# A change to a kernel

A Trainium2 kernel in raw Bass. Each change is traced through the code before it is run; then its result is given, and at the end why.

## The inputs

From the reference program:

~~~python
D_MODEL = 1024
BATCH = 1
SEQ = 256
DEPTH = 2
N_A = DEPTH // 2
N_B = DEPTH - N_A
N_DENSE = (DEPTH + 1) // 2
N_MOE = DEPTH // 2
GLA_HEADS = 4
GLA_DK = D_MODEL // 2 // GLA_HEADS
GLA_DV = D_MODEL // GLA_HEADS
GLA_QK = GLA_HEADS * GLA_DK
GLA_V = GLA_HEADS * GLA_DV
GLA_GATE_RANK = 16
GLA_GATE_NORM = 16.0
GLA_CHUNK = 64
GLA_IN = 2 * GLA_QK + GLA_V + GLA_GATE_RANK + GLA_V
SB_HEADS = 8
SB_HEAD_DIM = D_MODEL // SB_HEADS
SB_BLOCK = 128
FFN_DIM = 2816
N_EXPERTS = 8
TOP_K = 2
EXPERT_DIM = 3584
RMS_EPS = 1e-6
DEPTH_2 = 1
HEAD_DIM = 64
A_HEADS = D_MODEL // 128
B_HEADS = D_MODEL // 256
C_HEADS = D_MODEL // 256
A_DIM = A_HEADS * HEAD_DIM
B_DIM = B_HEADS * HEAD_DIM
C_DIM = C_HEADS * HEAD_DIM
D_MIX = A_DIM + B_DIM + C_DIM
IN_SPLITS = (A_DIM, A_DIM, A_DIM, A_HEADS, 2 * B_DIM, B_DIM, B_HEADS, B_HEADS, B_DIM, C_DIM, C_DIM, C_DIM, C_DIM)
IN_WIDTH = 3 * A_DIM + A_HEADS + 4 * B_DIM + 2 * B_HEADS + 4 * C_DIM
Q_BLOCK = 128
MLSTM_CHUNK = 64
EPS = 1e-6
def setup_inputs(seed=0):
    out = dict(first_inputs(seed))
    for name, value in second_inputs(seed + 1).items():
        if name != "x":
            out[name + "_2"] = value
    return out
def setup_inputs(seed=0):
    import zlib
    import numpy as np
    out = dict(_drawn_inputs(seed))
    spreads = {}
    factors = {'norm_mix_g_2': 2.69,
     'a_q_g_2': 4.95,
     'a_k_g_2': 6.463,
     'out_g_2': 3.938,
     'norm_ffn_g_2': 4.613,
     'ffn_conv_b_2': 4.601}
    for name, (base, spread) in spreads.items():
        noise = np.random.default_rng([zlib.crc32(name.encode()), seed]).standard_normal(out[name].shape)
        drawn = base * np.exp(spread * noise) if base else spread * noise
        out[name] = __import__('jax').numpy.asarray(drawn.astype(out[name].dtype))
    for name, factor in factors.items():
        out[name] = (out[name] * factor).astype(out[name].dtype)
    return out
~~~

## The kernel

This version passes the check below. Parts that the changes do not touch are left out, as marked.

~~~python
def build(nc, IN, out):
    import concourse.bass as bass
    from concourse import mybir
    from contextlib import ExitStack
    F32, F32R, I32 = mybir.dt.float32, mybir.dt.float32r, mybir.dt.int32
    ACT, ALU, AX = mybir.ActivationFunctionType, mybir.AluOpType, mybir.AxisListType
    P = 128
    _, S, D = IN["x"].shape
    TT = S // P
    KD = D // P
    EPS = 1e-6
    NEG = -1e30
    F1 = IN["ffn_w_gate"].shape[2]
    F2 = IN["w_down_2"].shape[1]
    _, NE, _, FE = IN["moe_w_gate"].shape
# ... lines 16 to 25 left out
    EJ = 512
    NEJ = FE // EJ
# ... lines 28 to 41 left out
    with ctx:
        def sb(name, shape, dt=F32):
            return ctx.enter_context(nc.sbuf_tensor(name, shape, dt))
        sems = {}
        def sg(name):
            if name not in sems:
                sems[name] = ctx.enter_context(nc.semaphore(name))
            return sems[name]
# ... lines 50 to 84 left out
        bank = [ctx.enter_context(nc.psum_tensor(f"bank{b}", [P, 512], F32)) for b in range(8)]
        ar_at = [0]
        def ar_reset(at=0):
# ... lines 88 to 95 left out
        at = [0, 0, 0]
# ... lines 97 to 238 left out
        def see(eng, label):
            b, n = turns[label]
            eng.wait_ge(full[b], n + 1)
            return bank[b]
# ... lines 243 to 338 left out
        class Hi(Split):
            def one(self, i):
# ... lines 341 to 346 left out
                nc.scalar.activation(wh[:, i % NW, :], raw[:, i % NR, :], ACT.Copy).then_inc(hi_ready[ph], 1)
# ... lines 348 to 355 left out
        for j in range(NEJ):
# ... lines 357 to 359 left out
        uorder += [("d", NEJ - 1, 0), ("d", NEJ - 1, 1)]
        UC = len(uorder)
# ... lines 362 to 427 left out
        xg = ar(KD * P).rearrange("p (k s) -> p k s", k=KD)
        xgh, xgl = xTh[:, :, 0:P], xTl[:, :, 0:P]
# ... lines 430 to 480 left out
        def _(sp):
# ... lines 482 to 490 left out
            def load_expert(c, e):
                kind, j, k = uorder[c % UC]
                ee = e + c // UC
                to, arrived = moe_raw(c)
                if kind == "d":
# ... lines 496 to 498 left out
                else:
                    src = IN["moe_w_gate" if kind == "g" else "moe_w_up"][0, bass.ds(ee, 1), k * (D // 2):(k + 1) * (D // 2),
# ... lines 501 to 682 left out
        def _(act):
# ... lines 684 to 686 left out
            def split_x(blocks, src=xT, written=None, to=xTh):
                for i, (lab, ix) in enumerate(blocks):
# ... lines 689 to 692 left out
                    A(V.activation(to[ix], src[ix], ACT.Copy), "xh_ready")
# ... lines 694 to 719 left out
            def query(b):
                A(V.activation(g["Q"][:, b * 512:(b + 1) * 512], see(act, ("q", b))[:, :], ACT.Copy, scale=GDK ** -0.5),
                  frees=("q", b))
                hi.upto(pos["q", b] + NW)
            def key(b):
                A(V.activation(g["K"][:, b * 512:(b + 1) * 512], see(act, ("k", b))[:, :], ACT.Copy), frees=("k", b))
# ... lines 726 to 738 left out
            def value(c, t):
                A(V.activation(gv[:, t, c * 512:(c + 1) * 512], see(act, ("v", c, t))[:, :], ACT.Copy), frees=("v", c, t))
# ... lines 741 to 752 left out
            value(0, 0)
            value(0, 1)
            value(1, 0)
            for t in range(TT):
                squares(t, 0)
            value(1, 1)
# ... lines 759 to 769 left out
            def ffn(f, conv):
                for j in range(NJ1):
# ... lines 772 to 781 left out
                        last_tap(0, gp)
                        hi.upto(min(pos[f, j, "g"] + NW, len(pieces) - 1))
                        gone(act, (f, j, "g"))
                        A(V.activation(f_sg[:, j % 2, :], f_cu[:, j % 2, 0:512], ACT.Silu), "silu_" + f)
                        last_tap(1, see(act, (f, j, "u")))
                    else:
                        if j >= 2:
                            act.wait_ge(sg("act_" + f), j - 1)
                        A(V.activation(f_sg[:, j % 2, :], gp[:, :], ACT.Silu), frees=(f, j, "g"))
                    hi.upto(min(pos[f, j, "g"] + NW, len(pieces) - 1))
                    act.wait_ge(sg("act_" + f), j + 1)
                    A(V.activation(acth[:, j % 2, :], f_act[:, j % 2, :], ACT.Copy), "acth_" + f)
                hi.upto(min(pos[f, NJ1 - 1, "d"] + NW - 1, len(pieces) - 1))
            split_x(quarters("n1"))
            hi.upto(pos[("wo", 1), 1] + NW)
            ffn("f1", False)
            norm(lambda t: [("f1", "acc", t, 0), ("f1", "acc", t, 1)])
            split_x(quarters("n2"), written="kv_x")
            hi.upto(pos["sk", 1])
            def value(c, t):
                A(V.activation(sv[:, t, c * 512:(c + 1) * 512], see(act, ("sv", c, t))[:, :], ACT.Copy), frees=("sv", c, t))
            for t in range(TT):
                value(0, t)
            hi.upto(pos[("sv", 0), 1] + NW)
            for b in range(4):
                A(V.activation(skT[:, 2 * b:2 * b + 2, :].rearrange("p h s -> p (h s)"), see(act, ("sk", b))[:, :], ACT.Copy),
                  frees=("sk", b))
                hi.upto(pos["sk", b] + NW)
            for t in range(TT):
                value(1, t)
                split_x(quarters("n2")[2 * t:2 * t + 2], xq)
            hi.upto(pos["sq", 3])
            def decays(hp):
                h2 = slice(2 * hp, 2 * hp + 2)
                for hd in (2 * hp, 2 * hp + 1):
                    A(V.activation(sE[:, hd, :], see(act, ("z", hd))[:, 0:384], ACT.Abs))
                A(V.activation(sE[:, h2, :], sE[:, h2, :], ACT.Exp, scale=-1.0))
            def logs(hp):
                h2 = slice(2 * hp, 2 * hp + 2)
                A(V.activation(sE[:, h2, :], sE[:, h2, :], ACT.Ln, bias=c_one), "sb_ln")
            for b in range(4):
                A(V.activation(sqT[:, 2 * b:2 * b + 2, :].rearrange("p h s -> p (h s)"), see(act, ("sq", b))[:, :],
                               ACT.Copy, scale=float(P) ** -0.5), frees=("sq", b))
                if b < 3:
                    hi.upto(pos["sq", b] + NW)
                if b:
                    decays(b - 1)
                if b == 2:
                    for hp in range(2):
                        logs(hp)
            decays(3)
            for hp in range(2, 4):
                logs(hp)
            for hd in range(SH):
                A(V.activation(sU[:, hd, :], see(act, ("stay", hd))[:, 0:384], ACT.Exp), frees=("stay", hd))
            split_x(head_pairs)
            hi.upto(pos["sq", 3] + NW)
            def moe_hi(at, c):
                s = (M0 + c) % NW
                src, arrived = moe_raw(c)
                act.wait_ge(arrived, at(16 * (PC // NRX), 16 * (c // NRX + 1)))
                if c >= NW:
                    act.wait_ge(sg("moe_used"), at(PC, c - NW + 1))
                V.activation(wh[:, s, :], src, ACT.Copy).then_inc(sg("hi_moe"), 1)
            def at_first(a, b):
                return b
            for c in range(2):
                released(act, N_PRE - NW + c)
                moe_hi(at_first, c)
            norm(lambda t: [("swo", 0, t), ("swo", 1, t)])
            for c in range(2, NW):
                released(act, N_PRE - NW + c)
                moe_hi(at_first, c)
            act.wait_ge(sg("rt_max"), 1)
# ... lines 856 to 866 stand in the diff
                        n = NEJ * i + j
                        act.wait_ge(sg("moe_Tfull"), at(2 * NEJ, n + 1))
                        V.activation(eactTh[:, 4 * (n % 2):4 * (n % 2) + 4, :], bank[4][:, :].rearrange("p (k s) -> p k s", k=4),
                                     ACT.Copy).then_inc(sg("moe_actTh"), 1)
                    for q, (kind, j, k) in enumerate(uorder):
                        c = UC * i + q
                        if kind == "g" and k == 1:
                            n = NEJ * i + j
                            act.wait_ge(sg("moe_used"), at(PC, c + 1))
                            act.wait_ge(sg("moe_act"), at(2 * NEJ, n + 1))
                            V.activation(esg[:, n % 2, :], bank[n % 2][:, :], ACT.Silu).then_inc(sg("moe_silu"), 1)
                        tail = (kind, j, k) == ("d", NEJ - 2, 1)
                        if kind == "g" and k == 1 and j >= 1:
                            actT_hi(j - 1)
                        if (kind, j, k) == ("d", NEJ - 2, 0):
                            actT_hi(NEJ - 1)
                        if kind == "d" and j == NEJ - 1:
                            if k == 0:
                                act.wait_ge(sg("moe_yfull"), at(2, i + 1))
                            else:
                                act.wait_ge(sg("moe_used"), at(PC, UC * (i + 1)))
# ... lines 888 to 893 stand in the diff
                            hi.upto(N_PRE + c + NW - PC)
                        if (kind, j, k) == ("g", 4, 1):
# ... lines 896 to 902 stand in the diff
                A(V.activation(junk, h[:, t, :], ACT.Square, accum_out=ssq[:, 2 * t:2 * t + 1]), "ssq_ready")
                act.wait_ge(sg("hg"), t + 1)
                A(V.activation(junk, xn[:, t, :], ACT.Square, accum_out=ssq[:, 2 * t + 1:2 * t + 2]), "ssq_ready")
            split_x(quarters("n4"))
            for c0, n, to in ((C_AV, AD, b_av), (C_BV, BD, b_bv), (C_BO, BD, b_bo), (C_CI, BD, b_ci), (C_CG, BD, b_cg)):
                act.dma_start(to, IN["b_in_2"][0:1, c0:c0 + n].to_broadcast([P, n])).then_inc(sg("tmb_in"), 16)
            hi.upto(pos["ak", 0])
            act.wait_ge(sg("c_pre"), 1)
            A(V.activation(m["Q"], m["Q"], ACT.Silu))
            A(V.activation(m["K"], m["E"], ACT.Sigmoid, scale=-1.0), "c_sig")
            A(V.activation(m["qt"], m["W"], ACT.Exp, scale=-1.0))
            A(V.activation(lbp, lbp, ACT.Exp), "c_lb")
            A(V.activation(m["qt"], m["qt"], ACT.Ln, bias=c_one), "c_ln")
            hi.upto(pos["ak", 1])
            act.wait_ge(sg("c_ls"), 1)
            A(V.activation(m["W"], m["W"], ACT.Exp), "c_exp")
            act.wait_ge(sg("c_mixd"), 1)
            A(V.activation(m["W"], m["W"], ACT.Ln), "c_ln2")
            act.wait_ge(sg("hl_A"), 1)
            def ahead(i):
                for nm in hl_pieces.get(i - 1, []):
                    if nm in pos:
                        hi.upto(pos[nm] + NW)
                if i == 4:
                    act.wait_ge(sg("row_abs"), 1)
                    A(V.activation(cS[0:72, :], cS[0:72, :], ACT.Exp, scale=-1.0))
                    A(V.activation(mS[0:72, :], mS[0:72, :], ACT.Exp, scale=-1.0))
            exps("hl", m, ahead)
            hi.upto(pos[("av",), 1] + NW)
            act.wait_ge(sg("aqk"), 1)
            A(V.activation(rs[:, 0:4 * S], aq.rearrange("p b s -> p (b s)"), ACT.Square))
            A(V.activation(rs[:, 4 * S:8 * S], ak.rearrange("p b s -> p (b s)"), ACT.Square), "qk_sq")
            A(V.activation(cS[0:72, :], cS[0:72, :], ACT.Ln, bias=c_one[0:72, :]))
            A(V.activation(mS[0:72, :], mS[0:72, :], ACT.Ln, bias=c_one[0:72, :]), "row_ln")
            for i in range(4):
                A(V.activation(rs[:, i * 512:(i + 1) * 512], see(act, ("qkss", i))[:, :], ACT.Ln, scale=1.0 / HD, bias=c_eps),
                  frees=("qkss", i))
            for i in range(2):
                A(V.activation(rs[:, i * 4 * S:(i + 1) * 4 * S], rs[:, i * 4 * S:(i + 1) * 4 * S], ACT.Exp, scale=-0.5), "qk_rstd")
            A(V.activation(cg[:, :, :], cg[:, :, :], ACT.Silu))
            for t in range(TT):
                gone(act, ("bvo", t))
            A(V.activation(bog[:, :, :], bog[:, :, :], ACT.Sigmoid), "gates")
            def probs(hd):
                act.wait_ge(sg("s_max"), hd + 1)
                for t in range(TT):
                    sl = sS[:, hd % 3, 0:P] if t == 0 else sS[:, hd % 3, P:3 * P]
                    k = hd * TT + t
                    A(V.activation(sl, sl, ACT.Exp, bias=nmx[:, k:k + 1], accum_out=asum[:, k:k + 1]), "s_exp")
            probs(0)
            for hd in range(AH):
                if hd + 1 < AH:
                    probs(hd + 1)
                if hd == 2:
                    hi.upto(pos[("w2", 1), 1])
                A(V.activation(pTs[:, hd % 2, :], see(act, ("pT", hd))[:, 0:384], ACT.Copy), frees=("pT", hd))
            act.wait_ge(sg("b_pre"), 12)
            A(V.activation(bc[:, :, :], bc[:, :, :], ACT.Silu), "b_act")
            act.wait_ge(sg("o_fox"), 1)
            A(V.activation(osq[:, 0:TT * AD].rearrange("p (t n) -> p t n", t=TT), o_all[:, :, 0:AD], ACT.Square))
            A(V.activation(osq[:, TT * AD:TT * (AD + BD)].rearrange("p (t n) -> p t n", t=TT), o_all[:, :, AD + BD:D], ACT.Square),
              "o_sq")
            mt = see(act, "mT")[:, :].rearrange("p (a t r) -> p a t r", a=2, t=TT)
            A(V.activation(em.rearrange("p (t h) -> p t h", t=TT), mt[:, 0, :, 0:BH], ACT.Exp, scale=-1.0))
            A(V.activation(iT.rearrange("p (t h) -> p t h", t=TT), mt[:, 1, :, 0:BH], ACT.Copy), frees="mT")
            for hd in range(BH):
                gone(act, ("P2", hd))
                for st in range(TT):
                    sl = Dm[:, hd % 2, 0:S] if st == 0 else Dm[:, hd % 2, S:384]
                    A(V.activation(sl, sl, ACT.Exp, bias=iT[:, st * BH + hd:st * BH + hd + 1]), "d_exp")
            split_x(quarters("yy", True)[0:2])
            act.wait_ge(sg("o_lstm"), 1)
            A(V.activation(osq[:, TT * (AD + BD):TT * D].rearrange("p (t n) -> p t n", t=TT), o_all[:, :, AD:AD + BD], ACT.Square),
              "o_sq")
# ... lines 977 to 983 left out
        def _(dve):
# ... lines 985 to 1258 left out
            C(V.tensor_tensor(cmp1, cmp1, cmp2, ALU.add))
            C(V.tensor_reduce(rank, cmp1, AX.X, ALU.add))
            C(V.tensor_scalar(selx, rank, 1.5, None, ALU.is_lt), "rt_sel")
            C(V.tensor_reduce(mx, lg, AX.X, ALU.max))
            C(V.tensor_tensor(ex, lg, bcast(mx, [P, TT, NE]), ALU.subtract), "rt_max")
            pp = see(dve, "pos")[:, 0:TT * NE].rearrange("p (t e) -> p t e", t=TT)
            C(V.scalar_tensor_tensor(lg, pp, 1.0, selx, ALU.add, ALU.mult), frees="pos")
            for k in range(2):
                C(V.tensor_scalar(pm[:, k * NE:(k + 1) * NE, :], lg.rearrange("p t e -> p e t"), -1.0 - P * k, None, ALU.add))
            iota2 = iota[:, :].unsqueeze(1).to_broadcast([P, TT, P])
            def onehot(u, value):
                pmu = pm[:, bass.ds(u, 1), :].rearrange("p a t -> p (a t)")
                V.tensor_tensor(oh, iota2, pmu.unsqueeze(2).to_broadcast([P, TT, P]), ALU.is_equal).then_inc(sg("moe_oh"), 1)
                dve.wait_ge(sg("moe_oh"), value)
            def gates_now(u):
                V.tensor_copy(gnow, gt[:, bass.ds(u, 1), :].rearrange("p a t -> p (a t)")).then_inc(sg("moe_gates"), 1)
            def gather_out(half, b, value):
                dve.wait_ge(sg("moe_xgfull"), value)
                V.tensor_tensor(xg[:, 4 * half:4 * half + 4, :], b[:, :].rearrange("p (k s) -> p k s", k=4),
                                cols("ffn_norm", KD + 4 * half, 4).unsqueeze(2).to_broadcast([P, 4, P]),
                                ALU.mult).then_inc(sg("moe_xg"), 1)
            def xg_lo(half, value):
                hs = slice(4 * half, 4 * half + 4)
                dve.wait_ge(sg("moe_xh"), value)
                V.tensor_tensor(xgl[:, hs, :], xg[:, hs, :], xgh[:, hs, :].bitcast(F32), ALU.subtract).then_inc(sg("moe_xl"), 1)
            onehot(0, 1)
            C(V.tensor_reduce(cmax[0:1, 0:1], see(dve, "cnt")[0:1, 0:NE], AX.X, ALU.max), frees="cnt")
            C(V.tensor_scalar(cmax[0:1, 1:2], cmax[0:1, 0:1], P + 0.5, float(NPAIR), ALU.is_gt, ALU.mult))
            C(V.tensor_copy(more_i[0:1, 0:1], cmax[0:1, 1:2]), "more_ready")
            tick("moe_act")
            tick("moe_act")
            tick("moe_h")
            for half in range(2):
                gather_out(half, bank[7 if half == 0 else 0], half + 1)
            for half in range(2):
                xg_lo(half, half + 1)
            dve.wait_ge(sg("rt_exp"), 1)
            C(V.tensor_tensor(ex, ex, selx, ALU.mult))
            C(V.tensor_reduce(exs, ex, AX.X, ALU.add))
            C(V.reciprocal(exs, exs))
            for k in range(2):
                C(V.tensor_tensor(gt[:, k * NE:(k + 1) * NE, :], ex.rearrange("p t e -> p e t"),
                                  exs.unsqueeze(1).to_broadcast([P, NE, TT]), ALU.mult))
            gates_now(0)
            for c in range(2, NW):
                moe_lo_one(at_first, c)
            def experts(at, more_follow):
                for i in range(2):
                    def actT_lo(j):
                        n = NEJ * i + j
                        ks = slice(4 * (n % 2), 4 * (n % 2) + 4)
                        dve.wait_ge(sg("moe_actTh"), at(2 * NEJ, n + 1))
                        V.tensor_tensor(eactTl[:, ks, :], bank[4][:, :].rearrange("p (k s) -> p k s", k=4),
                                        eactTh[:, ks, :].bitcast(F32), ALU.subtract).then_inc(sg("moe_actTl"), 1)
                    def weights_lo(q):
                        if UC * i + q + NW < PC or more_follow:
                            moe_lo_one(at, UC * i + q + NW)
                    for q, (kind, j, k) in enumerate(uorder[:-2]):
                        if kind == "g" and k == 1 and j >= 1:
                            actT_lo(j - 1)
                        if (kind, j, k) == ("d", NEJ - 2, 0):
                            actT_lo(NEJ - 1)
                        if kind == "u" and k == 1:
                            n = NEJ * i + j
                            dve.wait_ge(sg("moe_used"), at(PC, UC * i + q + 1))
                            dve.wait_ge(sg("moe_silu"), at(2 * NEJ, n + 1))
                            V.tensor_tensor(eact[:, n % 2, :], esg[:, n % 2, :], bank[2 + n % 2][:, :],
                                            ALU.mult).then_inc(sg("moe_act"), 1)
                        weights_lo(q)
                        if not more_follow and UC * i + q + NW >= PC:
                            lo.upto(N_PRE + UC * i + q + NW - PC)
                        if kind == "u" and k == 1 and j == 4:
                            dve.wait_ge(sg("moe_ohfull"), at(2, i + 1))
                            V.tensor_copy(ghot, bank[7][:, S:S + 1]).then_inc(sg("moe_ghot"), 1)
# ... lines 1333 to 1347 stand in the diff
                        hs = h[:, t, half * 512:(half + 1) * 512]
                        V.tensor_tensor(hs, hs, bank[(7, 4, 5, 6)[q]][:, :], ALU.add).then_inc(sg("moe_h"), 1)
                    weights_lo(UC - 2)
                    weights_lo(UC - 1)
            more = pairs(dve, experts)
            dve.wait_ge(sg("fg_in"), 16)
            for t in range(TT):
                dve.wait_ge(sg("moe_h"), more * 8 + (8 * NPAIR + 1 - (TT - 1 - t)))
                C(V.tensor_tensor(xn[:, t, :], h[:, t, :], fgain, ALU.mult), "hg")
            def both_means(t):
                a, b = slice(2 * t, 2 * t + 1), slice(2 * t + 1, 2 * t + 2)
                dve.wait_ge(sg("ssq_ready"), ssqs[0] + 2 * (t + 1))
                C(V.tensor_scalar(ms[:, a], ssq[:, a], 1.0 / D, EPS, ALU.mult, ALU.add))
                C(V.tensor_scalar(ms[:, b], ssq[:, b], 1.0 / D, None, ALU.mult))
                C(V.scalar_tensor_tensor(ms[:, b], ms[:, a], EPS, ms[:, b], ALU.mult, ALU.add), "ms_ready")
            def scale_both(t):
                root()
                C(V.tensor_scalar(xn[:, t, :], xn[:, t, :], rstd[:, 2 * t + 1:2 * t + 2], None, ALU.mult), "xn_ready")
            both_means(0)
            scale_both(0)
            both_means(1)
            ssqs[0] += 2 * TT
            tile_first("n4", [(xT, "norm_mix_g_2", 0)], lambda: scale_both(1))
            for t in range(TT):
                C(V.scalar_tensor_tensor(h[:, t, :], h[:, t, :], rstd[:, 2 * t:2 * t + 1], fgain, ALU.mult, ALU.mult))
            lo.upto(N_PRE + NW - 1)
            dve.wait_ge(sg("mix_zero"), 1)
            def fm_bias(dst, lab, nm, r0):
                C(V.tensor_tensor(dst, see(dve, lab)[:, :].rearrange("p (e s) -> p e s", e=2),
                                  bcast(cols(nm, r0, 2), [P, 2, S]), ALU.add), frees=lab)
            q3 = m["Q"].rearrange("p (e s) -> p e s", e=2)
            f3 = m["E"].rearrange("p (e s) -> p e s", e=2)
            fm_bias(q3, ("cqf", 0), "cqf_b", 0)
            lo.upto(pos["aq", 1])
            fm_bias(f3, ("cqf", 1), "cqf_b", 2)
            lbl = cols("lb_logits_2", 0, 2)
            C(V.tensor_tensor(lbp, lbl, lbl, ALU.subtract))
            C(V.scalar_tensor_tensor(m["W"], m["E"], -1.0, m["E"], ALU.mult, ALU.max), "c_pre")
            dve.wait_ge(sg("c_lb"), 1)
            C(V.reciprocal(lb1, lbp))
            C(V.tensor_tensor(lbp, lbp, lb1, ALU.mult))
            C(V.tensor_tensor(lbp, lbp, lbp, ALU.subtract))
            C(V.tensor_scalar(lbp, lbp, 0.0, None, ALU.max))
            C(V.tensor_scalar(lb1, lbp, -1.0, 1.0, ALU.mult, ALU.add))
            dve.wait_ge(sg("c_ln"), 1)
            C(V.scalar_tensor_tensor(m["A"], m["E"], 0.0, m["qt"], ALU.min, ALU.subtract))
            C(V.tensor_scalar(m["W"], m["A"], -1.0, 80.0, ALU.mult, ALU.min), "c_ls")
            C(V.memset(m["E"], 0.0))
            C(V.memset(m["qt"], 0.0))
            dve.wait_ge(sg("c_exp"), 1)
            for b in range(2):
                bs = slice(b * S, (b + 1) * S)
                C(V.tensor_scalar(m["W"][:, bs], m["W"][:, bs], lbp[:, b:b + 1], lb1[:, b:b + 1], ALU.mult, ALU.add))
                C(V.tensor_scalar(m["K"][:, bs], m["K"][:, bs], lb1[:, b:b + 1], None, ALU.mult))
            tick("c_mixd")
            dve.wait_ge(sg("c_ln2"), 1)
            C(V.tensor_tensor(m["A"], m["A"], m["W"], ALU.add), "hl_A")
            rw = slice(0, 72)
            dve.wait_ge(sg("tmb_in"), 16 * 5)
            for t in range(TT):
                ps = see(dve, ("cig", t))
                C(V.tensor_tensor(ci[:, t, :], ps[:, 0:BD], b_ci, ALU.add), "ci")
                C(V.tensor_tensor(cg[:, t, :], ps[:, BD:2 * BD], b_cg, ALU.add), frees=("cig", t))
            def projections(i):
                for nm in hl_pieces.get(i, []):
                    if nm == "rows":
                        for lab in ("cf", "bi", "bf"):
                            see(dve, lab)
                        C(V.memset(xT[:, 0:5, :], 0.0))
                        for lab, dst, k in (("cf", ncS, 0), ("bi", iF, 1), ("bf", nM, 2)):
                            C(V.tensor_scalar(dst[rw, :], see(dve, lab)[rw, 0:S], vT[rw, 0, R_G + 2 + k:R_G + 3 + k], None, ALU.add),
                              frees=lab)
                        C(V.scalar_tensor_tensor(cS[rw, :], ncS[rw, :], -1.0, ncS[rw, :], ALU.mult, ALU.max))
                        C(V.scalar_tensor_tensor(mS[rw, :], nM[rw, :], -1.0, nM[rw, :], ALU.mult, ALU.max), "row_abs")
# ... lines 1422 to 1529 left out
        def _(pe):
            T = nc.tensor
            def take(label):
# ... lines 1533 to 1535 left out
                return bank[b]
# ... lines 1537 to 1595 left out
            def out_proj(nm, between={}):
                def part(c, t, half):
                    lab, i = (nm, c, t), pos[(nm, c), half]
                    ps = take(lab) if half == 0 else bank[turns[lab][0]]
# ... lines 1600 to 1732 left out
            def ffn(f):
                def down(j):
# ... lines 1735 to 1738 left out
                    for t in range(TT):
                        for half in range(2):
                            lab = (f, "acc", t, half)
                            ps = take(lab) if j == 0 else bank[turns[lab][0]]
# ... lines 1743 to 1768 left out
                gone(pe, ("sk", hd // 2))
                gone(pe, ("sq", hd // 2))
                ps = take(("z", hd))
                T.matmul(ps[:, 0:S], skT[:, hd, 0:P], sqT[:, hd, :], start=True, stop=True)
                done(T.matmul(ps[:, S:384], skT[:, hd, P:S], sqT[:, hd, P:S], start=True, stop=True), ("z", hd))
            def sums(hd):
                pe.wait_ge(sg("sb_keep"), hd + 1)
                ps = take(("stay", hd))
                T.matmul(ps[:, 0:384], ident[:, :], sU[:, hd, :], start=True, stop=False)
                T.matmul(ps[:, 0:P], nafter[:, :], sT[:, hd, 0:P], start=False, stop=False)
                T.matmul(ps[:, P:S], nafter[:, :], sT[:, hd, P:S], start=False, stop=False)
                T.matmul(ps[:, P:S], nones, sT[:, hd, S:384], start=False, stop=False)
                done(T.matmul(ps[:, S:384], nafter[:, :], sT[:, hd, S:384], start=False, stop=True), ("stay", hd))
            for b in range(4):
                fm(("sq", b), b == 0)
                if b:
                    for hd in (2 * b - 2, 2 * b - 1):
                        scores(hd)
            pe.wait_ge(sg("masks2"), 1)
            pe.wait_ge(sg("nones"), 1)
            sums(0)
            for hd in (SH - 2, SH - 1):
                scores(hd)
            for hd in range(1, SH):
                sums(hd)
            for c in range(2):
                for t in range(TT):
                    gone(pe, ("sv", c, t))
            for hp in range(SH // 2):
                ps = take(("so", hp))
                for i in range(2):
                    hd = 2 * hp + i
                    pe.wait_ge(sg("sb_wm"), hd + 1)
                    vs = slice(hd * P, (hd + 1) * P)
                    T.matmul(ps[:, i * S:i * S + P], sv[:, 0, vs], sU[:, hd, 0:P], start=True, stop=True)
                    T.matmul(ps[:, i * S + P:(i + 1) * S], sv[:, 0, vs], sU[:, hd, P:S], start=True, stop=False)
                    ins = T.matmul(ps[:, i * S + P:(i + 1) * S], sv[:, 1, vs], sU[:, hd, S:384], start=False, stop=True)
                done(ins, ("so", hp))
            out_proj("swo")
            norm("n3")
            pe.wait_ge(sg("rt_in"), 16)
            ps = take("lg")
            for t in range(TT):
                x_done("n3", [t])
                for k in range(KD):
                    ins = T.matmul(ps[:, t * NE:(t + 1) * NE], xT[:, k, t * P:(t + 1) * P], wrt[:, k, :],
                                   start=(k == 0), stop=(k == KD - 1))
            done(ins, "lg")
            pe.wait_ge(sg("rt_sel"), 1)
            ps = take("pos")
            T.matmul(ps[:, 0:NE], before3[:, 0, :], selx[:, 0, :], start=True, stop=True)
            T.matmul(ps[:, NE:2 * NE], before3[:, 1, :], selx[:, 0, :], start=True, stop=False)
            done(T.matmul(ps[:, NE:2 * NE], before3[:, 0, :], selx[:, 1, :], start=False, stop=True), "pos")
            ps = take("cnt")
            T.matmul(ps[:, 0:NE], before3[:, 1, :], selx[:, 0, :], start=True, stop=False)
            done(T.matmul(ps[:, 0:NE], before3[:, 1, :], selx[:, 1, :], start=False, stop=True), "cnt")
            for b in range(8):
                pe.wait_ge(freed[b], uses_before_moe[b])
            def gather(half, b):
                for k in range(4):
                    kk = 4 * half + k
                    for t in range(TT):
                        ins = T.matmul(b[:, k * P:(k + 1) * P], xn[:, t, kk * P:(kk + 1) * P], oh[:, t, :],
                                       start=(t == 0), stop=(t == TT - 1))
                ins.then_inc(sg("moe_xgfull"), 1)
            pe.wait_ge(sg("moe_oh"), 1)
            gather(0, bank[7])
            gather(1, bank[0])
            def used(ins):
                ins.then_inc(sg("moe_used"), 1)
            def experts(at, more_follow):
                def here(c, k):
                    moe_split(pe, at, c)
                    return of(wh, M0 + c, k), of(wl, M0 + c, k)
# ... lines 1843 to 1848 stand in the diff
                                ins = mm3(b[:, :], xgh[:, kk, :], xgl[:, kk, :], h_[:, k, :], l_[:, k, :], kk == 0, kk == KD - 1)
                            used(ins)
                    def transposed(j):
                        n = NEJ * i + j
                        pe.wait_ge(sg("moe_act"), at(2 * NEJ, n + 3))
                        for k in range(4):
                            ins = T.transpose(bank[4][:, k * P:(k + 1) * P], eact[:, n % 2, k * P:(k + 1) * P], ident[:, :])
                        ins.then_inc(sg("moe_Tfull"), 1)
                    def down(j, between=None):
                        n = NEJ * i + j
                        pe.wait_ge(sg("moe_actTl"), at(2 * NEJ, n + 1))
                        for part in range(2):
                            if part and between is not None:
                                between()
                            h_, l_ = here(UC * i + upos["d", j, part], 2)
                            for k in range(2):
                                kk = 4 * (n % 2) + 2 * part + k
                                for half in range(2):
                                    hs = slice(half * 512, (half + 1) * 512)
                                    ins = mm3(bank[5 + half][:, :], eactTh[:, kk, :], eactTl[:, kk, :], h_[:, k, hs], l_[:, k, hs],
                                              j == 0 and part == 0 and k == 0, False)
                            used(ins)
                    def last_down():
                        n = NEJ * i + NEJ - 1
                        pe.wait_ge(sg("moe_actTl"), at(2 * NEJ, n + 1))
                        for half in range(2):
                            hs = slice(half * 512, (half + 1) * 512)
                            for part in range(2):
                                h_, l_ = here(UC * i + upos["d", NEJ - 1, part], 2)
                                for k in range(2):
                                    kk = 4 * (n % 2) + 2 * part + k
                                    ins = mm3(bank[5 + half][:, :], eactTh[:, kk, :], eactTl[:, kk, :], h_[:, k, hs], l_[:, k, hs],
                                              False, part == 1 and k == 1)
                                if half:
                                    used(ins)
                            if half == 0:
                                ins.then_inc(sg("moe_yfull"), 1)
                    def scatter(t, half, b):
                        hs = slice(half * 512, (half + 1) * 512)
# ... lines 1888 to 1894 stand in the diff
                        gate_up(bank[n % 2], "g", j)
                        if j == 1:
                            pe.wait_ge(sg("moe_h"), at(8, 4 * i + 1))
                        if j:
                            transposed(j - 1)
                        gate_up(bank[2 + n % 2], "u", j)
                        if j == NEJ - 1:
                            down(j - 1, lambda: transposed(NEJ - 1))
                        elif j:
                            down(j - 1)
                        if j == 3:
                            pe.wait_ge(sg("moe_gates"), at(2, i + 1))
                            for t in range(TT):
                                T.transpose(bank[7][:, t * P:(t + 1) * P], oh[:, t, :], ident[:, :])
                            for t in range(TT):
                                ins = T.matmul(bank[7][:, S:S + 1], oh[:, t, :], gnow[:, t:t + 1], start=(t == 0), stop=(t == TT - 1))
                            ins.then_inc(sg("moe_ohfull"), 1)
# ... lines 1912 to 1923 stand in the diff
            pe.wait_ge(sg("more_ready"), 1)
            for pair in range(NPAIR - 2):
                experts(lambda a, b: pair * a + b, True)
            more = pe.value_load(more_i[0:1, 0:1], min_val=0, max_val=NPAIR)
            with pe.Fori(0, more + 1) as again:
                experts(lambda a, b: again * a + ((NPAIR - 2) * a + b), True)
            experts(lambda a, b: more * a + ((NPAIR - 1) * a + b), False)
            pe.wait_ge(sg("moe_h"), more * 8 + (8 * NPAIR + 1))
            norm("n4")
            x_first()
            tm(("cig",), [0])
            x_rest()
            tm(("cig",), [1])
            for b in range(2):
                fm(("cqf", b))
            def rows():
                pe.wait_ge(sg("ws_in"), 96)
                for i, nm in enumerate(("cf", "bi", "bf")):
                    ps = take(nm)
                    for k in range(KD):
                        ins = T.matmul(ps[0:72, 0:S], ws[:, k, WS0[i]:WS0[i] + 72], xT[:, k, :], start=(k == 0), stop=(k == KD - 1))
                    done(ins, nm)
            def project(i):
                for nm in hl_pieces.get(i, []):
                    if nm == "rows":
                        rows()
                    elif nm[0] == "av":
                        tm(("av",), [nm[1]])
                    else:
                        fm(nm)
            levels("hl", m, False, project, lambda: pe.wait_ge(sg("hl_A"), 1))
            tm(("bvo",), [0])
            pe.wait_ge(sg("qk_sq"), 1)
            for i in range(4):
                done(T.matmul(take(("qkss", i))[:, :], pair64[:, :], rs[:, i * 512:(i + 1) * 512], start=True, stop=True),
                     ("qkss", i))
            tm(("bvo",), [1])
            pe.wait_ge(sg("ci"), TT)
            for t in range(TT):
                ps = take(("co", t))
                for hd in range(CH):
                    b, hf = hd // 2, hd % 2
                    o = ps[:, hd * HD:(hd + 1) * HD]
                    cs = slice(hd * HD, (hd + 1) * HD)
                    if t:
                        T.matmul(o, m["crs"][:, hf * 256 + b * P:hf * 256 + (b + 1) * P], ci[:, 0, cs], start=True, stop=False)
                    ins = T.matmul(o, m["att"][:, hf, (2 * t + b) * P:(2 * t + b + 1) * P], ci[:, t, cs], start=(t == 0), stop=True)
                done(ins, ("co", t))
            pe.wait_ge(sg("qk_n"), 2)
            pe.wait_ge(sg("c_rows"), 1)
            ao = [take(("ao", t)) for t in range(TT)]
            def fox_scores(hd):
                b, r = hd // 2, slice(64 * (hd % 2), 64 * (hd % 2) + 64)
                ps = take(("s", hd))
                for t in range(TT):
                    o, ks = (ps[:, 0:P], slice(0, P)) if t == 0 else (ps[:, P:3 * P], slice(0, S))
                    T.matmul(o, aq[r, b, t * P:(t + 1) * P], ak[r, b, ks], start=True, stop=False)
                    ins = T.matmul(o, sel[r, hd, :], ncS[r, ks], start=False, stop=True)
                done(ins, ("s", hd))
            def fox_values(hd):
                gone(pe, ("pT", hd))
                cs = slice(hd * HD, (hd + 1) * HD)
                i0 = T.matmul(ao[0][:, cs], pTs[:, hd % 2, 0:P], av[:, 0, cs], start=True, stop=True)
                T.matmul(ao[1][:, cs], pTs[:, hd % 2, P:S], av[:, 0, cs], start=True, stop=False)
                i1 = T.matmul(ao[1][:, cs], pTs[:, hd % 2, S:384], av[:, 1, cs], start=False, stop=True)
                if hd == AH - 1:
                    done(i0, ("ao", 0))
                    done(i1, ("ao", 1))
            def fox_transposes(hd):
                ps = take(("pT", hd))
                pe.wait_ge(sg("s_exp"), TT * (hd + 1))
                for i in range(3):
                    ins = T.transpose(ps[:, i * P:(i + 1) * P], sS[:, hd % 3, i * P:(i + 1) * P], ident[:, :])
# ... lines 1997 to 2050 left out
def kernel(**inputs):
# ... lines 2052 to 2057 left out
    for name, a in inputs.items():
        a = np.ascontiguousarray(a)
        arrays[f"in_{name}"] = a
        aps[name] = nc.dram_tensor(f"in_{name}", a.shape, mybir.dt.from_np(a.dtype), kind="ExternalInput").ap()
    shape = inputs["x"].shape
    out = nc.dram_tensor("out_0", shape, mybir.dt.float32, kind="ExternalOutput").ap()
# ... lines 2064 to 2066 left out
~~~

## The check

Each version is built for the chip and then run in the instruction-level simulator with its race detector on. The run must end, and the outputs must be finite and agree with the reference within bounds. A version can fail by a data race, a semaphore race, a deadlock, NaN or inf, wrong values, a read of memory that it has not written, or a refusal by the build. The simulator fills memory that was never written with NaN and refuses most reads of bytes that still belong to an earlier tile.

## Change 1, to the kernel above

~~~diff
--- before.py
+++ after.py
@@ -856,11 +856,11 @@
             A(V.activation(ex[:, :, :], ex[:, :, :], ACT.Exp), "rt_exp")
             act.dma_start(fgain, IN["final_norm"].rearrange("(a d) -> a d", a=1).to_broadcast([P, D])).then_inc(sg("fg_in"), 16)
             act.wait_ge(sg("more_ready"), 1)
-            def xg_hi(value):
-                for half in range(2):
-                    act.wait_ge(sg("moe_xg"), value + half)
-                    V.activation(xgh[:, 4 * half:4 * half + 4, :], xg[:, 4 * half:4 * half + 4, :], ACT.Copy).then_inc(sg("moe_xh"), 1)
-            xg_hi(1)
+            def xg_hi(half, value):
+                act.wait_ge(sg("moe_xg"), value)
+                V.activation(xgh[:, 4 * half:4 * half + 4, :], xg[:, 4 * half:4 * half + 4, :], ACT.Copy).then_inc(sg("moe_xh"), 1)
+            for half in range(2):
+                xg_hi(half, half + 1)
             def experts(at, more_follow):
                 for i in range(2):
                     def actT_hi(j):
@@ -888,6 +888,8 @@
                             act.wait_ge(sg("moe_ghot"), at(2, i + 1))
                             V.activation(eyh[:, k * 512:(k + 1) * 512], bank[5 + k][:, :], ACT.Copy,
                                          scale=ghot).then_inc(sg("moe_yh"), 1)
+                            if k == 1:
+                                xg_hi(1, at(4, 2 * i + 4))
                         if c + NW < PC or more_follow:
                             moe_hi(at, c + NW)
                         else:
@@ -896,7 +898,7 @@
                             act.wait_ge(sg("moe_ohfull"), at(2, i + 1))
                             V.activation(ohT[:, :], bank[7][:, 0:S], ACT.Copy).then_inc(sg("moe_ohT"), 1)
                         if tail:
-                            xg_hi(at(4, 2 * i + 3))
+                            xg_hi(0, at(4, 2 * i + 3))
             more = pairs(act, experts, hi)
             for t in range(TT):
                 act.wait_ge(sg("moe_h"), more * 8 + (8 * NPAIR + 1 - (TT - 1 - t)))
@@ -1333,15 +1335,15 @@
                             gates_now(at(2, i + 1))
                             onehot(at(2, i + 1), at(2, i + 2))
                         if (kind, j, k) == ("d", NEJ - 2, 1):
-                            for half in range(2):
-                                gather_out(half, bank[7] if half == 0 else bank[(NEJ * (i + 1)) % 2], at(4, 2 * i + 3 + half))
-                            for half in range(2):
-                                xg_lo(half, at(4, 2 * i + 3 + half))
+                            gather_out(0, bank[7], at(4, 2 * i + 3))
+                            xg_lo(0, at(4, 2 * i + 3))
                     for half in range(2):
                         hs = slice(half * 512, (half + 1) * 512)
                         dve.wait_ge(sg("moe_yh"), at(4, 2 * i + half + 1))
                         V.scalar_tensor_tensor(eyl[:, hs], bank[5 + half][:, :], ghot, eyh[:, hs].bitcast(F32),
                                                ALU.mult, ALU.subtract).then_inc(sg("moe_yl"), 1)
+                    gather_out(1, bank[(NEJ * (i + 1) + 1) % 2], at(4, 2 * i + 4))
+                    xg_lo(1, at(4, 2 * i + 4))
                     for q in range(4):
                         t, half = q % 2, q // 2
                         dve.wait_ge(sg("moe_scfull"), at(8, 4 * i + q + 1))
@@ -1843,6 +1845,8 @@
                 for i in range(2):
                     def gate_up(b, kind, j):
                         for half in range(2):
+                            if kind == "g" and j == 0:
+                                pe.wait_ge(sg("moe_xl"), at(4, 2 * i + 1 + half))
                             h_, l_ = here(UC * i + upos[kind, j, half], 4)
                             for k in range(4):
                                 kk = 4 * half + k
@@ -1888,7 +1892,6 @@
                         T.matmul(b[:, :], ohT[:, t * P:(t + 1) * P], eyh[:, hs], start=True, stop=False)
                         T.matmul(b[:, :], ohT[:, t * P:(t + 1) * P], eyl[:, hs],
                                  start=False, stop=True).then_inc(sg("moe_scfull"), 1)
-                    pe.wait_ge(sg("moe_xl"), at(4, 2 * i + 2))
                     for j in range(NEJ):
                         n = NEJ * i + j
                         pe.wait_ge(sg("moe_act"), at(2 * NEJ, n + 1))
@@ -1912,12 +1915,12 @@
                     pe.wait_ge(sg("moe_oh"), at(2, i + 2))
                     pe.wait_ge(sg("moe_ohT"), at(2, i + 1))
                     gather(0, bank[7])
-                    gather(1, bank[(NEJ * (i + 1)) % 2])
                     last_down()
-                    pe.wait_ge(sg("moe_xg"), at(4, 2 * i + 4))
+                    pe.wait_ge(sg("moe_xg"), at(4, 2 * i + 3))
                     pe.wait_ge(sg("moe_yl"), at(4, 2 * i + 1))
                     scatter(0, 0, bank[7])
                     scatter(1, 0, bank[4])
+                    gather(1, bank[(NEJ * (i + 1) + 1) % 2])
                     pe.wait_ge(sg("moe_yl"), at(4, 2 * i + 2))
                     scatter(0, 1, bank[5])
                     scatter(1, 1, bank[6])
~~~

### Trace

1. The diff, hunk by hunk.
   - ACT prelude: `xg_hi` now takes one half and one value; the calls are (0,1) and (1,2). Buffers xg, xgh; semaphores moe_xg, moe_xh.
   - ACT, last down piece, k == 1: `xg_hi(1, at(4, 2 * i + 4))` is added after the eyh half 1 write.
   - ACT tail: only half 0, value 2i+3.
   - DVE: at ("d", NEJ-2, 1) only half 0 from bank 7. Half 1 moves after the two eyl instructions, and its bank becomes `(NEJ * (i + 1) + 1) % 2`.
   - PE `gate_up`: moe_xl is awaited per half at g, j == 0 (2i+1, 2i+2); the single wait for 2i+2 before the j loop is gone.
   - PE tail: `gather(1, ...)` moves behind `scatter(1, 0, bank[4])` into the other bank, and the moe_xg wait drops from 2i+4 to 2i+3.

2. Prelude counts on ACT and DVE. NEJ = 3584/512 = 7. ACT waits moe_xg 1 and then 2, as the old loop `value + half` did. DVE gives moe_xg 1, 2, then waits moe_xh 1, 2 and gives moe_xl 1, 2. Every value is unchanged.

3. Bank numbers. For i=0 the late gather uses bank[(7+1)%2] = 0; the next expert's first gate has n=7, bank 1, and n=8 takes bank 0. For i=1 it uses bank[15%2] = 1; the next pair's first gate is n=0 in bank 0, and n=1 takes bank 1. PE and DVE use the same expression. The next expert's first gate therefore writes a different bank from the one that DVE is still reading.

4. Is the late gather's bank free of its old reader? For i=0, bank 0 last held g of n=6, read by Silu. `transposed(6)` waits moe_act 6+3 = 9: two ticks plus n=0..6. The product for n=6 waited for moe_silu 7, so Silu has read bank 0. For i=1, n=13 in bank 1 needs moe_act 16, with the same chain. `down(j - 1, lambda: transposed(NEJ - 1))` is ahead of the gather on PE.

5. Is that bank rewritten before `gather_out(1)` has read it? The next writer is g at j=1. Before it, g at j=0, half 1 waits moe_xl 2(i+1)+2, i.e. 4 after i=0. Increment 4 is `xg_lo(1)`, which waited moe_xh 4, given by ACT after moe_xg 4, given by `gather_out(1)`. The whole chain is explicit.

6. The very first gate differs: the prelude still has `gather(1, bank[0])`, and g at n=0 also writes bank 0, now after only moe_xl >= 1. Can PE overwrite bank 0 while DVE reads half 1? DVE's order is gather_out(0), gather_out(1), xg_lo(0), xg_lo(1). Increment 1 of moe_xl belongs to xg_lo(0), which stands behind gather_out(1). The explicit chain through moe_xh 1 reaches only gather_out(0), so this rests on DVE order.

7. Testing that order. The Trainium skill's PSUM page calls VectorE's queue strict FIFO, and its VectorE page warns that the drain does not make a same-engine read after write safe. Here the question is another one: whether an earlier read is over when a later instruction's completion increment arrives. The kernel already depends on this: DVE copies ghot from `bank[7][:, S:S + 1]`, then runs gates_now and onehot, while PE's `gather(0, bank[7])` waits only moe_oh and moe_ohT. moe_ghot is not awaited by PE, so a DVE increment issued behind the copy is what orders that PSUM read. The same kind of order covers gather_out(1) before xg_lo(0), with an additional semaphore wait in xg_lo(0). The suspicion closes on that, though more thinly than step 5.

8. Operands of the first gate half. `gate_up` half 0 uses kk 0..3, i.e. xgh/xgl columns written by half 0 only; moe_xl 2i+1 covers xgl and, through moe_xh, xgh. Half 1 uses kk 4..7 after 2i+2. The u pieces follow on PE.

9. Are xg, xgh and xgl overwritten too early? At i=0 PE's last readers of xgh/xgl are u at j=6, ahead of gather(0) and gather(1). Half 0's chain starts at moe_xgfull 3, half 1's at 4, both later on PE. xg half 1's old readers, ACT and xg_lo, finished before PE could use half 1 of that expert. Nothing collides.

10. moe_xgfull. PE emits gather(0) as increment 2i+3 and gather(1) as 2i+4, the same order as DVE's waits. For a pair this is four increments, matching `at(4, ...)`.

11. Does the new order form a cycle? For i=0:
   - PE: gather(0), last_down, moe_xg 3, moe_yl 1, two scatters, gather(1), moe_yl 2, two scatters.
   - DVE: gather_out(0) and xg_lo(0); eyl 0 on moe_yh 1; eyl 1 on moe_yh 2; gather_out(1) on moe_xgfull 4; xg_lo(1) on moe_xh 4; then the additions.
   - ACT: xg_hi(0) on moe_xg 3; eyh 0 on moe_yfull; its next weight piece; eyh 1 on moe_used; xg_hi(1) on moe_xg 4.

   eyh 1 is issued ahead of ACT's new wait, so eyl 1 is never blocked by it. gather(1) needs only moe_xg 3 and moe_yl 1. The weight piece between eyh 0 and eyh 1 waits on moe_used of last_down, not on gather(1). No cycle is found. Weights for last_down were queued NW pieces earlier; DVE's `weights_lo(UC - 2)` and `weights_lo(UC - 1)` stay behind the additions as before.

12. Scatter banks with the weaker moe_xg wait. scatter(0, 0) overwrites bank 7, read by gather_out(0), increment 2i+3: exactly the new value. Old increment 2i+4 guarded the half 1 bank, which no scatter touches. Banks 5 and 6 still wait moe_yl 2i+2.

13. oh and xn live longer now. The next onehot runs at j == 4 of the next expert after moe_ohfull, which PE issues at j == 3, behind gather(1). xn is rewritten under "hg" after moe_h counts that include scatter(0, 1) of the last expert, which PE issues after gather(1); the PSUM page has matmuls completing in program order.

14. End of the last pair. PE proceeds on the full moe_h count. Those additions stand behind xg_lo(1), which waited on moe_xh and so on gather_out(1); bank 1 is read before norm "n4" uses any bank. ACT's xgh write is ordered before its later split_x by the same chain: xg_lo(1) waited for its moe_xh, and ACT waits for the moe_h of the additions behind it.

15. A middle trip in the `Fori`: per pair moe_xl and moe_xg each rise by 4, and the waits inside use 1, 2, 3, 4 of that pair. Each semaphore has a single incrementing engine, so no other increment can meet a wait.

16. Weighing. No fault was found in counts, banks, lifetimes or waiting order. The riskiest new access is g of n=0 writing bank 0 after moe_xl 1, while the prelude's gather_out(1) read that bank; it is closed by DVE's queue order, on which the ghot copy and `gather(0, bank[7])` already rest. The forecast is that the version will pass, with a bank 0 race as the residual risk.

Verdict before the run: it passes the check (chance of passing: 85 in 100).

### Result

The version passed the check.

## Why change 1 passed

A near version failed with a data race:

~~~text
PsumBankConflict: PSUM bank conflict (core 0): DVE READ(bank1) and the earlier PE WRITE(bank1) both use PSUM bank 1, partitions 0-31, and nothing orders them: the earlier instruction is PE instruction #3193 and engine DVE is only synchronized with PE instructions through #3177.
Prior Instruction I-10335 :  PE Matmult out=[dt.float32@bank1_set:[[512, 128], [1, 512]]] in=[dt.float32r@wh_set+7680:[[8192, 128], [1, 512]], dt.float32r@xTl_set+768:[[2048, 128], [1, 128]]] start_tensor_calc=False stop_tensor_calc=False tile_size=(128, 128) tile_position=(0, 0)  update:S[moe_used]++1
[cut]
~~~

From that version to this one:

~~~diff
--- before.py
+++ after.py
@@ -1343,5 +1343,5 @@
                         V.scalar_tensor_tensor(eyl[:, hs], bank[5 + half][:, :], ghot, eyh[:, hs].bitcast(F32),
                                                ALU.mult, ALU.subtract).then_inc(sg("moe_yl"), 1)
-                    gather_out(1, bank[(NEJ * (i + 1)) % 2], at(4, 2 * i + 4))
+                    gather_out(1, bank[(NEJ * (i + 1) + 1) % 2], at(4, 2 * i + 4))
                     xg_lo(1, at(4, 2 * i + 4))
                     for q in range(4):
@@ -1921,5 +1921,5 @@
                     scatter(0, 0, bank[7])
                     scatter(1, 0, bank[4])
-                    gather(1, bank[(NEJ * (i + 1)) % 2])
+                    gather(1, bank[(NEJ * (i + 1) + 1) % 2])
                     pe.wait_ge(sg("moe_yl"), at(4, 2 * i + 2))
                     scatter(0, 1, bank[5])
~~~

The place that could break is the late half 1 gather. PE may now start the next expert's first gate when moe_xl shows half 0 only, while DVE has still to read the half 1 gather bank. `bank[(NEJ * (i + 1) + 1) % 2]` keeps them apart. With NEJ = 7 the gather uses bank 0 after i=0 and bank 1 after i=1, while the next first gate (`bank[n % 2]`) uses bank 1, then bank 0. The gather's bank is rewritten only by the gate of j=1. Before that, PE has passed the j=0 wait for half 1, moe_xl 2i+2. Its increment comes from `xg_lo(1)`, issued on DVE behind `gather_out(1)`.

The near version dropped the `+ 1` in both places, so gather and gate shared bank 1 after i=0. Its message shows a DVE read and a PE write of bank 1, unordered. The write reads xTl at +768 (3 × 256, so kk = 3) and updates moe_used, which fits the last matmul of the gate's half 0; the DVE read is likely `gather_out(1)`.

In the kernel before change 1, gather and gate shared a bank too, protected by `pe.wait_ge(sg("moe_xl"), at(4, 2 * i + 2))` ahead of the j loop. The deciding rule is the message's; the Trainium skill's PSUM page likewise treats a TensorE write and a VectorE read of one bank and quadrant at once as a collision.

The trace in hindsight. The forecast was right. Steps 3 and 5 decided it: different banks for the late gather and the next first gate, and the moe_xl wait before the gate of j=1. The near run confirms that the bank choice was the danger.

Step 15 is false in "the waits inside use 1, 2, 3, 4 of that pair": this holds for moe_xl, but moe_xg is awaited at offsets 3, 4, 5, 6 by ACT and 3, 5 by PE.

The residual doubt of steps 6 and 7, the prelude's bank 0 with PE held only to moe_xl 1, is settled for the checker by the pass; a simulator pass does not settle it for the chip.

To carry over. When a change splits one wait for a double-buffered PSUM consumer into per-half waits, check which bank the first released half writes against the bank that the late half's producer still holds for its reader.
